# A change to a kernel

A Trainium2 kernel in raw Bass. Each change is traced through the code before it is run; then its result is given, and at the end why.

## The inputs

From the reference program:

~~~python
D_MODEL = 2048
BATCH = 1
SEQ = 256
DEPTH = 2
GRID_W = 64
CTX_LEN = 256
HEAD_DIM = 128
A_Q_HEADS = 8
A_KV_HEADS = 2
B_Q_HEADS = 8
B_KV_HEADS = 2
WINDOW = 128
ATTN_BLOCK = 128
ROPE_THETA = 10000.0
AXIS_DIM = HEAD_DIM // 2
Q_WIDTH = (A_Q_HEADS + B_Q_HEADS) * HEAD_DIM
KV_WIDTH = (A_KV_HEADS + B_KV_HEADS) * HEAD_DIM
ATTN_IN_WIDTH = Q_WIDTH + 2 * KV_WIDTH
HYENA_ORDER = 2
HYENA_IN_WIDTH = (HYENA_ORDER + 1) * D_MODEL
SHORT_CONV = 3
FILTER_EMB = 33
FILTER_HIDDEN = 64
DECAY_TARGET = 1e-2
FAST_DECAY_PCT = 0.3
SLOW_DECAY_PCT = 1.5
MAX_DECAY = math.log(DECAY_TARGET) / FAST_DECAY_PCT
MIN_DECAY = math.log(DECAY_TARGET) / SLOW_DECAY_PCT
D_FF = 4 * D_MODEL
N_MOD = 6
N_ATTN_LAYERS = (DEPTH + 1) // 2
N_HYENA_LAYERS = DEPTH // 2
EPS = 1e-6
kernel_name = 'hybrid_swa_axial_hyena_dit_block'
_drawn_inputs = setup_inputs
def setup_inputs(seed: int = 0) -> dict:
    key = jax.random.key(seed)
    ks = iter(jax.random.split(key, 40))
    def nrm(shape, scale):
        return scale * jax.random.normal(next(ks), shape, jnp.float32)
    D = D_MODEL
    NA = N_ATTN_LAYERS
    NH = N_HYENA_LAYERS
    return {
        'x': nrm((BATCH, SEQ, D), 1.0),
        'c': nrm((BATCH, D), 1.0),
        'ctx': nrm((BATCH, CTX_LEN, D), 1.0),
        'c_ctx': nrm((D,), 1.0),
        'mod_w': nrm((DEPTH, D, N_MOD * D), 0.5 * D ** -0.5),
        'mod_b': nrm((DEPTH, N_MOD * D), 0.01),
        'norm_mix_g': 1.0 + nrm((DEPTH, D), 0.02),
        'norm_mlp_g': 1.0 + nrm((DEPTH, D), 0.02),
        'attn_w_in': nrm((NA, D, ATTN_IN_WIDTH), D ** -0.5),
        'attn_w_out': nrm((NA, Q_WIDTH, D), Q_WIDTH ** -0.5),
        'attn_sink': nrm((NA, A_Q_HEADS), 1.0),
        'attn_q_norm': 1.0 + nrm((NA, HEAD_DIM), 0.02),
        'attn_k_norm': 1.0 + nrm((NA, HEAD_DIM), 0.02),
        'hy_w_in': nrm((NH, D, HYENA_IN_WIDTH), D ** -0.5),
        'hy_b_in': nrm((NH, HYENA_IN_WIDTH), 0.01),
        'hy_conv_w': nrm((NH, SHORT_CONV, HYENA_IN_WIDTH), SHORT_CONV ** -0.5),
        'hy_conv_b': nrm((NH, HYENA_IN_WIDTH), 0.01),
        'hy_f_w1': nrm((NH, FILTER_EMB, FILTER_HIDDEN), FILTER_EMB ** -0.5),
        'hy_f_b1': nrm((NH, FILTER_HIDDEN), 0.1),
        'hy_f_freq1': 1.0 + nrm((NH, FILTER_HIDDEN), 0.02),
        'hy_f_w2': nrm((NH, FILTER_HIDDEN, FILTER_HIDDEN), FILTER_HIDDEN ** -0.5),
        'hy_f_b2': nrm((NH, FILTER_HIDDEN), 0.1),
        'hy_f_freq2': 1.0 + nrm((NH, FILTER_HIDDEN), 0.02),
        'hy_f_w3': nrm((NH, FILTER_HIDDEN, HYENA_ORDER * D), FILTER_HIDDEN ** -0.5),
        'hy_skip': nrm((NH, HYENA_ORDER, D), 0.5),
        'hy_w_out': nrm((NH, D, D), D ** -0.5),
        'hy_b_out': nrm((NH, D), 0.01),
        'mlp_w1': nrm((DEPTH, D, D_FF), D ** -0.5),
        'mlp_w2': nrm((DEPTH, D_FF, D), D_FF ** -0.5),
        'final_g': 1.0 + nrm((D,), 0.02),
    }
def setup_inputs(seed=0):
    import zlib
    import numpy as np
    out = dict(_drawn_inputs(seed))
    spreads = {}
    factors = {'norm_mix_g': 2.884,
     'norm_mlp_g': 4.523,
     'attn_sink': 64.0,
     'attn_q_norm': 8.0,
     'attn_k_norm': 8.0,
     'hy_b_in': 12.164,
     'hy_conv_b': 12.977,
     'hy_f_freq1': 4.704,
     'hy_f_freq2': 5.087,
     'hy_b_out': 200.0,
     'final_g': 24.79}
    for name, (base, spread) in spreads.items():
        noise = np.random.default_rng([zlib.crc32(name.encode()), seed]).standard_normal(out[name].shape)
        drawn = base * np.exp(spread * noise) if base else spread * noise
        out[name] = jnp.asarray(drawn.astype(out[name].dtype))
    for name, factor in factors.items():
        out[name] = (out[name] * factor).astype(out[name].dtype)
    return out
~~~

## The kernel

This version passes the check below. Parts that the changes do not touch are left out, as marked.

~~~python
import math
from contextlib import ExitStack
import numpy as np
import concourse.bass as bass
from concourse import mybir
P = 128
D = 2048
TOK = 256
KB = D // P
D_FF = 4 * D
GRID_W = 64
HEAD = 128
THETA = 10000.0
WINDOW = 128
EPS = 1e-6
QSCALE = HEAD ** -0.5
HEADS = 16
A_HEADS = 8
KV_HEADS = 4
# ... lines 20 to 27 left out
UNIT_KB = 4
UNIT_COLS = 256
SLAB = 1024
RING = 4
PE_SLABS = (1, 4, 7, 10, 12, 14)
# ... lines 33 to 39 left out
ds = bass.ds
VECS = {}
# ... lines 42 to 53 stand in the diff
    swap = np.zeros((P, P), f32)
    for m in range(P):
        swap[m ^ 32, m] = 1.0
    tok = np.arange(TOK)
    inv = THETA ** (-np.arange(0, HEAD // 2, 2, dtype=f32) / f32(HEAD // 2))
    ang = np.empty((P, TOK), f32)
    for m in range(P):
        pos = (tok // GRID_W if m < HEAD // 2 else tok % GRID_W).astype(f32)
        ang[m] = pos * f32(inv[m % 32])
    sign = np.where((np.arange(P) // 32) % 2 == 0, -1.0, 1.0)[:, None]
# ... lines 64 to 71 stand in the diff
    fwd = np.concatenate([np.cos(th), -np.sin(th)], 1).reshape(2, P, 2 * NFREQ).transpose(1, 0, 2)
    n = np.arange(TOK)[None] + TOK // 2
    ph = np.pi * (np.arange(NFREQ)[:, None] + 0.5) * n / TOK
# ... lines 75 to 85 left out
def build(nc, a):
    stack = ExitStack()
    def sem(name):
        return stack.enter_context(nc.semaphore(name))
    def sb(name, shape, dt=F32, scope=None):
        return (scope or stack).enter_context(nc.sbuf_tensor(name, shape, dt))
    with stack:
# ... lines 93 to 97 left out
        silu = sb("silu", [P, 2 * KB])
        silu_e = sb("silu_e", [P, 2 * KB])
        gain = sb("gain", [P, 2 * KB])
# ... lines 101 to 111 stand in the diff
        w_lo = sb("w_lo", [P, RING, UNIT_KB, UNIT_COLS], F32R)
        slab = sb("slab", [P, RING, SLAB])
        acc = sb("acc", [P, 2, SLAB])
        lo_sum = sb("lo_sum", [P, 2, 2, TOK])
        sum_sb = sb("sum_sb", [P, 2, 2, TOK])
        with ExitStack() as early:
# ... lines 118 to 127 left out
            acc_odd = sb("acc_odd", [P, 2, SLAB], scope=s)
            rows = sb("rows", [2, SLAB], scope=s)
            sum_sq = sb("sum_sq", [P, 4, 2 * TOK], scope=s)
# ... lines 131 to 143 stand in the diff
            hm = sb("hm", [P, 2, 4, TOK], scope=s)
            sq = sb("sq", [P, 2, 4, TOK], scope=s)
            rn = [sb(n, [P, 2 * TOK], scope=s) for n in ("rn_a", "rn_r", "rn_y")]
            rn.append(rn[1])
            xc = sb("xc", [P, KB, TOK], scope=s)
# ... lines 149 to 159 stand in the diff
            h_spec = sb("h_spec", [P, 4, 512], scope=s)
            y_spec = sb("y_spec", [P, 2, 4, 256], scope=s)
            fwd = sb("fwd", [P, 2, 2 * NFREQ], scope=s)
            back = sb("back", [P, 4, TOK], scope=s)
        ps = stack.enter_context(nc.psum_tensor("ps", [P, 8, 512], F32))
        spec_dram = nc.dram_tensor("spec_dram", (8, P, 4, 512), F32, kind="Internal").ap()
# ... lines 166 to 172 stand in the diff
        in_fw, in_w1, in_feats, in_fwd0 = sem("in_fw"), sem("in_w1"), sem("in_feats"), sem("in_fwd0")
        in_rope = sem("in_rope")
# ... lines 175 to 178 left out
        slab_landed = [sem(f"slab_landed{j}") for j in range(RING)]
# ... lines 180 to 182 left out
        slabs_used, acc_ready = sem("slabs_used"), sem("acc_ready")
# ... lines 184 to 190 left out
        tables = sem("tables")
# ... lines 192 to 201 left out
        k_swapped, k_v, k_squared, kq_sums, k_spread = (sem(n) for n in (
            "k_swapped", "k_v", "k_squared", "kq_sums", "k_spread"))
# ... lines 204 to 210 stand in the diff
            "turned", "tok_ready", "z_spec", "spec_v", "y_back"))
        conv_v = [sem("conv_v0"), sem("conv_v1")]
# ... lines 213 to 218 left out
        M_Q = 0
        M_KV, M_ATT = M_Q + 8, M_Q + 12
# ... lines 221 to 225 left out
        FIN_Q, FIN_KV, FIN_ATT, FIN_OUT, FIN_MLP0 = 1, 2, 3, 4, 5
# ... lines 227 to 229 left out
        class Slabs:
            def __init__(self, layer, halves, per, m4, first_kb=0):
                self.layer, self.halves, self.per, self.m4, self.kb0 = layer, halves, per, m4, first_kb
            def each(self, i, j0, n):
                nh = len(self.halves)
                for j in range(j0, j0 + n):
                    kb = self.kb0 + i * (self.per // nh) + j // nh
                    first = isinstance(kb, int) and kb == 0
                    yield j % RING, self.m4 + i * (self.per // RING) + j // RING, kb, j % nh, self.halves[j % nh], first
        def sp_slabs(e, sl, i, j0, n):
            for slot, m4, kb, _, h, _ in sl.each(i, j0, n):
                e.wait_ge(slabs_used, 4 * m4 + slot + 1)
                e.dma_start(slab[:, slot, :], a["mod_w"][sl.layer, ds(kb * P, P), ds(h * SLAB, SLAB)]
                            ).then_inc(slab_landed[slot], 16)
# ... lines 244 to 294 left out
        def dve_slabs(e, sl, i, j0, n):
            for slot, m4, kb, ac, _, first in sl.each(i, j0, n):
                e.wait_ge(slab_landed[slot], 16 * (m4 + 1))
                scale = silu[:, ds(kb, 1)]
                if first:
                    e.tensor_scalar(acc[:, ac], slab[:, slot], scale, None, ALU.mult).then_inc(slabs_used, 1)
                else:
                    e.wait_ge(slabs_used, 4 * m4 + slot + 5 - len(sl.halves))
                    e.scalar_tensor_tensor(acc[:, ac], slab[:, slot], scale, acc[:, ac],
                                           ALU.mult, ALU.add).then_inc(slabs_used, 1)
        def dve_finish(e, fin, dests):
            e.wait_ge(mod_cols, fin + 1)
            for h in range(len(dests)):
                ins = e.tensor_reduce(mod_part[:, h], ps[:, 4 + 2 * h:6 + 2 * h, :].rearrange("p a (b k) -> p (a b) k", k=P),
                                      AX.X, ALU.add)
            ins.then_inc(mod_summed, 1)
            e.wait_ge(mod_summed, fin + 1)
            for h, at in enumerate(dests):
                ins = e.tensor_tensor(mod[:, ds(at, half)], mod_part[:, h], vec("mod_b", at, half), ALU.add)
            ins.then_inc(mod_ready, 1)
            e.wait_ge(mod_ready, fin + 2)
# ... lines 316 to 498 left out
        def dve_rsqrt(e, r, sums, n, scale, eps, out, *waits, temps=(rs_a, rs_r, rs_y, rs_t)):
            for w in waits:
                e.wait_ge(*w)
            A, R, Y, Tm = (t[:, 0:n] for t in temps)
            e.tensor_scalar(A, sums, scale, eps, ALU.mult, ALU.add).then_inc(rs_v, 1)
            e.wait_ge(rs_v, 6 * r + 1)
            e.reciprocal(R, A).then_inc(rs_v, 1)
            e.wait_ge(rs_root, r + 1)
            e.tensor_tensor(Tm, Y, Y, ALU.mult).then_inc(rs_v, 1)
            e.wait_ge(rs_v, 6 * r + 3)
            e.tensor_tensor(Tm, Tm, A, ALU.mult).then_inc(rs_v, 1)
            e.wait_ge(rs_v, 6 * r + 4)
            e.tensor_scalar(Tm, Tm, -0.5, 1.5, ALU.mult, ALU.add).then_inc(rs_v, 1)
            e.wait_ge(rs_v, 6 * r + 5)
            e.tensor_tensor(out, Y, Tm, ALU.mult).then_inc(rs_v, 1)
            e.wait_ge(rs_v, 6 * r + 6)
# ... lines 515 to 522 left out
        def dve_normalise(e, k, src, gains_ap, shift_ap, c):
# ... lines 524 to 531 left out
            for kk in range(4):
                kb = ds(4 * c + kk, 1)
                if shift_ap is None:
                    ins = e.tensor_scalar(h[:, kk], h[:, kk], gains_ap[:, kb], None, ALU.mult)
                else:
                    ins = e.tensor_scalar(h[:, kk], h[:, kk], gains_ap[:, kb], shift_ap[:, kb],
                                          ALU.mult, ALU.add)
            ins.then_inc(normed, 1)
        def dve_norm_lo(e, k, dst, c):
            e.wait_ge(norm_hi, 4 * k + c + 1)
            e.tensor_tensor(dst[:, ds(4 * c, 4), TOK:2 * TOK], norm_part(k, c),
                            dst[:, ds(4 * c, 4), 0:TOK].bitcast(F32), ALU.subtract).then_inc(norm_ready, 1)
        def act_norm_hi(e, k, dst, c):
            e.wait_ge(normed, 8 * k + 2 * c + 2)
            e.activation(dst[:, ds(4 * c, 4), 0:TOK], norm_part(k, c), ACT.Copy).then_inc(norm_hi, 1)
        def dve_gain(e, n, dst, scale_cols, g):
            e.scalar_tensor_tensor(dst, scale_cols, 1.0, g, ALU.add, ALU.mult).then_inc(gains, 1)
            e.wait_ge(gains, n)
        def mods(layer, s_):
            return mod[:, (layer * N_MOD + s_) * KB:(layer * N_MOD + s_ + 1) * KB]
        NORM_X = (0, x, gain[:, 0:KB], mods(0, 0), lat)
# ... lines 553 to 561 stand in the diff
            return Slabs(1, [2 * q_ - 1 + down], 4, M_MLP0 + 8 * q_ + 4 * down)
        def sl_hy(c):
            return Slabs(1, [7 + c], 4, M_HY + 4 * c)
        SL_HOUT = Slabs(1, [11], 4, M_HOUT)
        HB = SLAB // P
        def mod_col(layer, half_):
            return layer * N_MOD * KB + half_ * HB
# ... lines 569 to 573 left out
        def _(e):
# ... lines 575 to 577 left out
            e.dma_start(const[:], a["const"]).then_inc(in_const, 16)
            e.dma_start(fwd0[:], a["fwd"]).then_inc(in_fwd0, 16)
            e.wait_ge(started, 1)
            with e.Fori(0, 2) as cc:
                for par in range(2):
                    c = 2 * cc + par
                    for j in range(16):
# ... lines 585 to 593 left out
                        if j in (4, 7):
                            name, dst, signal = (("x", x, in_x), ("ctx", xc, in_ctx))[j // 7]
                            e.dma_start(dst[:, ds(4 * c, 4), :], a[name][:, ds(4 * c, 4), :]).then_inc(signal, 16)
            for j in range(START_RING):
                e.wait_ge(start_free[j], 4 * 2 + 1)
            sp_call(e, T_Q, 4, a["attn_w_in"], 0, 0, SL_Q)
# ... lines 600 to 607 stand in the diff
                sp_call(e, T + 4, 4, a[f"mlp_w2_{layer}"], q_ * D, 0, sl_down)
            mlp(0, T_MLP0, 0, SL_UP0, sl_mlp0(0, 1))
            with e.Fori(1, w_ff) as q_:
# ... lines 611 to 629 left out
        @block.tensor
# ... lines 631 to 637 stand in the diff
            e.wait_ge(in_feats, 16)
# ... lines 639 to 644 left out
            e.wait_ge(in_const, 16)
            def pe_slab(c, r):
                j = PE_SLABS[r]
                e.wait_ge(start_landed[j % START_RING], 16 * (2 * c + j // START_RING + 1))
                pair = silu[:].rearrange("p (w k) -> p w k", w=2)[:, :, j]
                for b in range(2):
                    mm = e.matmul(ps[0:2, 4 + b, :], pair, start_slot(j)[:, b * 512:(b + 1) * 512],
                                  start=(r == 0), stop=(r == len(PE_SLABS) - 1))
                mm.then_inc(start_free[j % START_RING], 1)
            with e.Fori(0, 2) as cc:
                for par in range(2):
# ... lines 656 to 690 left out
                    for b in range(half):
                        mm = e.transpose(ps[:, 0, 2 * b:2 * b + 2], rows[:, b * P:(b + 1) * P], ident[0:2, 0:2])
                    mm.then_inc(start_turned, 1)
            e.wait_ge(sq_summed, 10)
            for c in range(4):
                mm = e.matmul(ps[:, 1, :], ones[:], sum_sq[:, c, :], start=(c == 0), stop=(c == 3))
            mm.then_inc(square_sums, 8)
# ... lines 698 to 706 left out
            e.wait_ge(mod_ready, FIN_KV + 2)
            for h in range(KV_HEADS):
                for tb in range(4):
# ... lines 710 to 718 stand in the diff
                for c in range(4):
                    e.wait_ge(k_squared, h + 1)
                    tb = (h * 4 + c) % 8
                    mm = e.matmul(ps[:, 6, tb:tb + 1], k_sq[:, 2 * h + c // 2, (c % 2) * P:(c % 2 + 1) * P],
                                  ones[:, 0:1], start=True, stop=True)
            mm.then_inc(kq_sums, 1)
            for hp in range(4):
                e.wait_ge(k_squared, 3 + hp)
                if hp == 0:
                    e.wait_ge(rs_v, 6 * 2 + 1)
                for h in range(2):
                    for tb in range(2):
                        col = (2 * hp + h) * 2 + tb
                        mm = e.matmul(ps[:, 6, 16 + col:17 + col], k_sq[:, 2 * (hp % 2) + h, tb * P:(tb + 1) * P],
                                      ones[:, 0:1], start=True, stop=True)
                mm.then_inc(kq_sums, 1)
            e.wait_ge(rs_v, 6 * 2 + 6)
            e.wait_ge(v_ready, 4)
            for h in range(2):
                for c in range(4):
                    mm = e.matmul(ps[:, h, c * P:(c + 1) * P], rs_k[:, 4 * h + c:4 * h + c + 1].to_broadcast([P, P]),
# ... lines 740 to 780 stand in the diff
                pe_iter(e, T_OUT + i, alt, lambda j: (head_ready, 2 + HEADS))
# ... lines 782 to 798 left out
            with e.Fori(0, 4) as c:
                for k in range(3):
                    pe_iter(e, T_HY + 3 * c + k, lat, lambda j: (norm_ready, 13 + j))
                def turn(o, hf):
                    if o == 0:
                        e.wait_ge(tapped, 4 * (3 * c + 3))
                    else:
                        e.wait_ge(conv_v[hf], 6 * c + 3)
                    for tb in range(2):
                        for fb in range(2):
                            mm = e.transpose(ps[:, hf, tb * 256 + fb * P:tb * 256 + (fb + 1) * P],
                                             u[:, 0, 2 * hf + fb, tb * P:(tb + 1) * P], ident)
                    mm.then_inc(turned, 1)
# ... lines 812 to 850 left out
        def _(e):
# ... lines 852 to 859 stand in the diff
            e.activation(hid_1[:], hid_a[:], ACT.Sin).then_inc(hid_sin, 1)
            e.wait_ge(hid_v, 14)
            e.activation(hid_2[:], hid_a[:], ACT.Sin).then_inc(hid_sin, 1)
            with e.Fori(0, 4) as c:
                for o in range(2):
                    e.wait_ge(spec_stored, 16 * (2 * c + o + 1))
                    for f in range(4):
                        e.wait_ge(spec_mm, 4 * (2 * c + o) + f + 1)
                        e.activation(spec[:, f], ps[:, 2 + f % 2, :], ACT.Copy).then_inc(spec_copied, 1)
                        if f == 0:
                            for b in range(4):
                                turned_taps = ps[:, 6 + b // 2, (b % 2) * TOK:(b % 2 + 1) * TOK]
                                e.activation(turned_taps, turned_taps, ACT.Square,
                                             accum_out=tap_sums[:, ds(o * KB + 4 * c + b, 1)])
# ... lines 874 to 876 left out
                    if o == 0:
                        e.wait_ge(sq_summed, 2 * c + 2)
                        for k, (src, landed) in enumerate(((x, in_x), (xc, in_ctx))):
                            e.wait_ge(landed, 16 * (c + 1))
                            e.activation(sq[:, k], src[:, ds(4 * c, 4), :], ACT.Square).then_inc(squares, 1)
                e.activation(rows[:].rearrange("w (b n) -> w b n", b=2), ps[0:2, 4:6, :], ACT.Copy).then_inc(rows_copied, 1)
# ... lines 883 to 889 left out
            for h in range(2):
                e.wait_ge(psum_free, 2 * (T_KV + 2))
                e.activation(k_sq[:, 2 * h:2 * h + 2, :].rearrange("p a t -> p (a t)"), kt[:, 2 + h, :],
                             ACT.Square).then_inc(k_squared, 1)
            for hp in range(4):
                e.wait_ge(kq_sums, 1 if hp < 2 else hp)
                e.activation(k_sq[:, 2 * (hp % 2):2 * (hp % 2) + 2, :], q[:, A_HEADS + 2 * hp:A_HEADS + 2 * hp + 2, :],
                             ACT.Square).then_inc(k_squared, 1)
            for h in range(KV_HEADS):
                e.wait_ge(vt_turned, h + 1)
# ... lines 900 to 940 stand in the diff
                norm = NORM_MLP[layer] if prev is None else None
# ... lines 942 to 961 left out
            with e.Fori(0, 4) as c:
# ... lines 963 to 972 left out
                for hf in range(2):
                    e.wait_ge(conv_v[hf], 6 * c + 6)
                    e.activation(alt[:, ds(4 * c + 2 * hf, 2), 0:TOK], u[:, 0, 2 * hf:2 * hf + 2], ACT.Copy).then_inc(z_hi, 1)
# ... lines 976 to 984 left out
        def _(e):
            e.sem_inc(split_ready, 8)
            e.sem_inc(psum_free, 2)
            e.sem_inc(slabs_used, 4)
            for j in range(START_RING):
                e.sem_inc(start_free[j], 1)
            e.sem_inc(mod_ready, 1)
            e.sem_inc(taps_ready, 4)
# ... lines 993 to 1002 stand in the diff
            e.tensor_scalar(silu_e[:], silu_e[:], 1.0, None, ALU.add).then_inc(silu_v, 1)
            e.wait_ge(silu_v, 1)
            e.reciprocal(silu[:], silu_e[:]).then_inc(silu_v, 1)
            e.wait_ge(silu_v, 2)
            e.tensor_tensor(silu[:], silu[:], vec("c", 0, 2 * KB), ALU.mult).then_inc(silu_v, 1)
            def hidden_arg(n, b, fr):
                e.wait_ge(hid_mm, n + 1)
                e.tensor_scalar(hid_a[:], ps[0:HID, n, 0:TOK], b, fr, ALU.add, ALU.mult).then_inc(hid_v, 1)
                e.wait_ge(hid_v, 7 * n + 1)
                e.tensor_scalar(hid_k[:], hid_a[:], 1.0 / (2.0 * math.pi), MAGIC, ALU.mult, ALU.add).then_inc(hid_v, 1)
                e.wait_ge(hid_v, 7 * n + 2)
                e.tensor_scalar(hid_k[:], hid_k[:], MAGIC, None, ALU.subtract).then_inc(hid_v, 1)
                parts = [6.28125, 0.0019340515136718750]
                parts.append(2.0 * math.pi - sum(parts))
                for m, part in enumerate(parts):
                    e.wait_ge(hid_v, 7 * n + 3 + m)
                    e.scalar_tensor_tensor(hid_a[:], hid_k[:], -part, hid_a[:], ALU.mult, ALU.add).then_inc(hid_v, 1)
# ... lines 1020 to 1025 left out
            with e.Fori(0, 2) as cc:
                for par in range(2):
# ... lines 1028 to 1055 left out
                    for w in range(2):
                        ins = e.tensor_reduce(mod_part[:, w], ps[:, 4 + 2 * w:6 + 2 * w, :].rearrange(
                            "p a (b k) -> p (a b) k", k=P), AX.X, ALU.add)
                    ins.then_inc(silu_v, 1)
                    e.wait_ge(silu_v, 4 + c)
                    e.tensor_tensor(start_part[:, :, ds(half * c, half)], mod_part[:],
                                    ps[:, 0, 0:2 * half].rearrange("p (b w) -> p w b", w=2), ALU.add).then_inc(start_summed, 1)
            e.wait_ge(start_summed, 5)
            for w, dst in enumerate((mod, mod_ctx)):
                ins = e.tensor_tensor(dst[:, 0:2 * KB], start_part[:, w], vec("mod_b", 0, 2 * KB), ALU.add)
            ins.then_inc(mod_ready, 1)
            e.sem_inc(mod_summed, 1)
# ... lines 1068 to 1071 left out
            dve_gain(e, 2, gain[:, KB:2 * KB], mod_ctx[:, KB:2 * KB], vec("mix_g", 0, KB))
            r = dve_call(e, T_Q, 4, None, Queries, SL_Q, None, NORM_X)
            dve_finish(e, FIN_Q, [mod_col(0, 4), mod_col(0, 5)])
# ... lines 1075 to 1179 stand in the diff
            dve_finish(e, FIN_OUT, [mod_col(0, 7), mod_col(0, 10)])
            dve_rsqrt(e, 4, ps[:, 6, 0:TOK], TOK, 1.0 / D, EPS, rs_tok[:, 0:TOK], (square_sums, 12), temps=rn)
# ... lines 1182 to 1197 left out
            e.tensor_tensor(gate_bias[:], mods(1, 2), vec("b_out", 0, KB), ALU.mult)
# ... lines 1199 to 1281 left out
def kernel(**inputs):
# ... lines 1283 to 1288 left out
    arrays["ctx"] = feature_major(i["ctx"][0])
    arrays["vecs"] = np.ascontiguousarray(np.concatenate([
# ... lines 1291 to 1297 stand in the diff
        f_w1, i["hy_f_w2"][0], i["hy_f_b1"].T, i["hy_f_freq1"].T, i["hy_f_b2"].T, i["hy_f_freq2"].T], 1))
    arrays["w3"] = i["hy_f_w3"][0].reshape(HID, 2, D)
# ... lines 1300 to 1312 left out
~~~

## The check

Each version is built for the chip and then run in the instruction-level simulator with its race detector on. The run must end, and the outputs must be finite and agree with the reference within bounds. A version can fail by a data race, a semaphore race, a deadlock, NaN or inf, wrong values, a read of memory that it has not written, or a refusal by the build. The simulator fills memory that was never written with NaN and refuses most reads of bytes that still belong to an earlier tile.

## Change 1, to the kernel above

~~~diff
--- before.py
+++ after.py
@@ -42,12 +42,13 @@
 _at = 0
 for _name, _n in (("c", KB), ("c_ctx", KB), ("mod_b", 2 * N_MOD * KB), ("mix_g", 2 * KB), ("mlp_g", 2 * KB),
                   ("final_g", KB), ("b_in", 3 * KB), ("conv_w", 9 * KB), ("conv_b", 3 * KB), ("skip", 2 * KB),
-                  ("b_out", KB), ("q_norm", 1), ("k_norm", 1), ("sink", A_HEADS)):
+                  ("b_out", KB), ("q_norm", 1), ("k_norm", 1), ("sink", HEADS)):
     VECS[_name] = _at
     _at += _n
 N_VECS = _at
 IDENT, SWAP, N_CONST = 0, P, 2 * P
-COS, SIN, MASK, N_ROPE = 0, TOK, 2 * TOK, 3 * TOK
+COS, SIN, MASK, N_ROPE = 0, TOK, 2 * TOK, 2 * TOK + KV_HEADS * 2 * P
+NO_SINK = -1e30
 def constants():
     f32 = np.float32
     ident = np.eye(P, dtype=f32)
@@ -64,8 +65,9 @@
     q = np.arange(P)[:, None]
     k = np.arange(P)[None]
     mask = np.stack([np.where(k + P - q <= WINDOW, 0.0, -1e30), np.where(q + P - k <= WINDOW, 0.0, -1e30)], 1)
+    mask = np.concatenate([mask, mask, 0.0 * mask, 0.0 * mask], 1)
     const = np.concatenate([ident, swap], 1)
-    rope = np.concatenate([np.cos(ang), np.sin(ang) * sign, mask.reshape(P, 2 * P)], 1)
+    rope = np.concatenate([np.cos(ang), np.sin(ang) * sign, mask.reshape(P, KV_HEADS * 2 * P)], 1)
     t = np.arange(TOK)[:, None]
     f = np.arange(NFREQ)[None] + 0.5
     th = np.pi * f * t / TOK
@@ -101,11 +103,12 @@
         gate_bias = sb("gate_bias", [P, KB])
         ones = sb("ones", [P, P])
         mod_part = sb("mod_part", [P, 2, SLAB // P])
-        neg_sink = sb("neg_sink", [P, A_HEADS])
+        neg_sink = sb("neg_sink", [P, HEADS])
+        sm = sb("sm", [P, 2, 4])
         rs_a, rs_r = sb("rs_a", [P, 32]), sb("rs_r", [P, 32])
         rs_y, rs_t = sb("rs_y", [P, 32]), sb("rs_t", [P, 32])
         tap_sums = sb("tap_sums", [P, 2 * KB])
-        rs_k, rs_q = sb("rs_k", [P, 8]), sb("rs_q", [P, 16])
+        rs_k, rs_q = sb("rs_k", [P, 8]), sb("rs_q", [P, 2 * HEADS])
         rs_filter = sb("rs_filter", [P, 32])
         raw = sb("raw", [P, RING, UNIT_KB, UNIT_COLS])
         w_hi = sb("w_hi", [P, RING, UNIT_KB, UNIT_COLS], F32R)
@@ -131,13 +134,13 @@
             fwd0 = sb("fwd0", [P, 2, 2 * NFREQ], scope=s)
         with ExitStack() as mid:
             s = mid
-            probs = sb("probs", [P, 2, 512], scope=s)
+            probs = sb("probs", [P, 4, 512], scope=s)
             probs_t = sb("probs_t", [P, 2, 4, TOK], scope=s)
-            q_rot = sb("q_rot", [P, 2, TOK], scope=s)
+            k_sq = probs_t[:, 0]
+            q_rot = sb("q_rot", [P, 2, 2, TOK], scope=s)
             q_sin = sb("q_sin", [P, 2, TOK], scope=s)
-            k_sq = sb("k_sq", [P, 4, TOK], scope=s)
-            sm = sb("sm", [P, 2, 4], scope=s)
             v = sb("v", [P, KV_HEADS, 4, HEAD], scope=s)
+            v_now = sb("v_now", [P, 4, HEAD], scope=s)
         lat = sb("lat", [P, KB, 2 * TOK], F32R)
         alt = sb("alt", [P, KB, 2 * TOK], F32R)
         with ExitStack() as s:
@@ -149,11 +152,9 @@
             rs_tok = sb("rs_tok", [P, 2 * TOK], scope=s)
         with ExitStack() as s:
             rope = sb("rope", [P, N_ROPE], scope=s)
-            swap_q, swap_k = sb("swap_q", [P, P], scope=s), sb("swap_k", [P, P], scope=s)
             q = sb("q", [P, HEADS, TOK], scope=s)
             kt = sb("kt", [P, KV_HEADS, 2 * TOK], scope=s)
             vt = sb("vt", [P, KV_HEADS, 2 * TOK], scope=s)
-            cos_q, cos_k = sb("cos_q", [P, TOK], scope=s), sb("cos_k", [P, TOK], scope=s)
         with ExitStack() as s:
             u = sb("u", [P, 3, 4, TOK], scope=s)
             z_tok = sb("z_tok", [P, 2, 2, 256], scope=s)
@@ -166,7 +167,7 @@
         ident = const[:, IDENT:IDENT + P]
         swap = const[:, SWAP:SWAP + P]
         cos, sin = rope[:, COS:COS + TOK], rope[:, SIN:SIN + TOK]
-        mask = rope[:, MASK:MASK + 2 * P].rearrange("p (b k) -> p b k", b=2)
+        mask = rope[:, MASK:N_ROPE].rearrange("p (h b k) -> p h b k", h=KV_HEADS, b=2)
         def vec(name, i=0, n=1):
             return vecs[:, ds(VECS[name] + i, n)]
         in_const, in_vecs, in_x, in_ctx = sem("in_const"), sem("in_vecs"), sem("in_x"), sem("in_ctx")
@@ -204,7 +205,8 @@
         q_swapped, q_v = sem("q_swapped"), sem("q_v")
         scores, scored_v, row_max, exp_done, prob_v, probs_turned, probs_copied = (sem(n) for n in (
             "scores", "scored_v", "row_max", "exp_done", "prob_v", "probs_turned", "probs_copied"))
-        scored_w = sem("scored_w")
+        scored_w, recip_v, v_copied = sem("scored_w"), sem("recip_v"), sem("v_copied")
+        b_scaled = sem("b_scaled")
         head_out, head_hi, head_ready = sem("head_out"), sem("head_hi"), sem("head_ready")
         h_landed = sem("h_landed")
         turned, tok_ready, z_spec, spec_v, y_back = (sem(n) for n in (
@@ -553,9 +555,19 @@
         NORM_CTX = (1, xc, gain[:, KB:2 * KB], mod_ctx[:, 0:KB], alt)
         NORM_MLP = ((2, x, gain[:, 0:KB], mods(0, 3), lat), (4, x, gain[:, 0:KB], mods(1, 3), lat))
         NORM_HY = (3, x, gain[:, 0:KB], mods(1, 0), lat)
+        def after(n, k):
+            return not isinstance(n, int) or n >= k
+        def all_steps(e, step):
+            for i in range(8):
+                step(0, i)
+            with e.Fori(1, KV_HEADS - 1) as kv:
+                for i in range(8):
+                    step(kv, i)
+            for i in range(11):
+                step(KV_HEADS - 1, i, True)
         SL_Q = Slabs(0, [4, 5], 8, M_Q)
         SL_KV = Slabs(0, [6], 8, M_KV)
-        SL_ATT = [Slabs(0, [8, 9], 4, M_ATT + n, 2 * n) for n in range(8)]
+        SL_ATT = Slabs(0, [8, 9], 8, M_ATT)
         SL_OUT = Slabs(0, [7, 10], 8, M_OUT)
         SL_UP0 = Slabs(0, [11], 4, M_MLP0)
         def sl_mlp0(q_, down):
@@ -600,8 +612,8 @@
             e.wait_ge(norm_ready, 8)
             e.dma_start(rope[:], a["rope"]).then_inc(in_rope, 16)
             sp_call(e, T_KV, 2, a["attn_w_in"], 0, KV_COL, SL_KV)
-            for n in range(8):
-                sp_slabs(e, SL_ATT[n], 0, 0, 4)
+            with e.Fori(0, KV_HEADS) as kv:
+                sp_slabs(e, SL_ATT, kv, 0, 8)
             sp_call(e, T_OUT, 4, a["attn_w_out"], 0, 0, SL_OUT)
             def mlp(layer, T, q_, sl_up, sl_down):
                 sp_call(e, T, 4, a[f"mlp_w1_{layer}"], 0, q_ * D, sl_up)
@@ -631,7 +643,6 @@
         def _(e):
             e.sem_inc(units_done, 8)
             e.sem_inc(taps_mm, 4)
-            e.sem_inc(scores, 1)
             e.sem_inc(mod_cols, 1)
             e.wait_ge(started, 1)
             e.wait_ge(in_fw, 16)
@@ -710,9 +721,9 @@
                     mm = e.transpose(ps[:, h, tb * P:(tb + 1) * P], vt[:, h, tb * P:(tb + 1) * P], ident)
                 mm.then_inc(vt_turned, 1)
             for pr in range(2):
-                e.wait_ge(tables, 5)
+                e.wait_ge(b_scaled, 1 + pr)
                 for h in range(2):
-                    mm = e.matmul(ps[:, 4 + pr, h * TOK:(h + 1) * TOK], swap_k[:] if pr else swap,
+                    mm = e.matmul(ps[:, 4 + pr, h * TOK:(h + 1) * TOK], swap,
                                   kt[:, 2 * pr + h, 0:TOK], start=True, stop=True)
                 mm.then_inc(k_swapped, 1)
             for h in range(2):
@@ -740,41 +751,44 @@
                                   ident, start=True, stop=True)
             mm.then_inc(k_spread, 1)
             e.wait_ge(k_v, 6)
-            def pe_heads(kv, n, pair):
-                e.wait_ge(q_v, 3 * n + 3)
-                e.matmul(ps[:, 0, :], swap if kv < 2 else swap_q[:], q[:, ds(4 * kv + 2 * pair, 2), :],
-                         start=True, stop=True).then_inc(q_swapped, 1)
-                e.wait_ge(q_v, 3 * n + 6)
-                def score(j):
-                    e.wait_ge(exp_done, 4 * n + j + 1)
-                    e.matmul(ps[:, 1 + j % 2, :], q_rot[:, j // 2, (j % 2) * P:(j % 2 + 1) * P], kt[:, kv, :],
-                             start=True, stop=True).then_inc(scores, 1)
-                def turn(j):
-                    e.wait_ge(prob_v, 4 * n + j + 1)
-                    e.wait_ge(probs_copied, 4 * n + j + 1)
+            def swap_pair(pair):
+                if not isinstance(pair, int) or pair:
+                    e.wait_ge(q_v, 3 * pair)
+                e.matmul(ps[:, 0, :], swap, q[:, ds(2 * pair, 2), :], start=True, stop=True).then_inc(q_swapped, 1)
+            def pe_step(kv, i, last=False):
+                n = 8 * kv + i
+                if i < 8:
+                    if i % 4 == 0:
+                        e.wait_ge(q_v, 3 * (2 * kv + i // 4) + 3)
+                    if after(n, 2):
+                        e.wait_ge(exp_done, n - 1)
+                    e.matmul(ps[:, 1 + i % 2, :], q_rot[:, i // 4, i // 2 % 2, (i % 2) * P:(i % 2 + 1) * P],
+                             kt[:, ds(kv, 1), :], start=True, stop=True).then_inc(scores, 1)
+                    if i == 1:
+                        swap_pair(2 * kv + 1)
+                    if i == 5 and not last:
+                        swap_pair(2 * kv + 2)
+                if after(n, 2) and i < 10:
+                    e.wait_ge(prob_v, n - 1)
+                    if after(n, 4):
+                        e.wait_ge(probs_copied, n - 3)
                     for kc in range(4):
-                        mm = e.transpose(ps[:, 3 + j % 2, kc * P:(kc + 1) * P], probs[:, j % 2, kc * P:(kc + 1) * P], ident)
+                        mm = e.transpose(ps[:, 3 + i % 2, kc * P:(kc + 1) * P],
+                                         probs[:, (i - 2) % 4, kc * P:(kc + 1) * P], ident)
                     mm.then_inc(probs_turned, 1)
-                def values(h):
-                    e.wait_ge(probs_copied, 4 * n + 2 * h + 2 + 2)
-                    e.wait_ge(head_ready, 2 * n + h + 1)
+                if after(n, 4) and i % 2 == 0:
+                    head = 4 * kv + i // 2 - 2
+                    if i == 4:
+                        e.wait_ge(v_copied, kv + 1)
+                    e.wait_ge(probs_copied, n - 2)
+                    e.wait_ge(head_ready, head + 1)
+                    at = (i // 2) % 2
                     for kc in range(4):
-                        mm = e.matmul(ps[:, 5 + h, 0:TOK], v[:, kv, kc, :], probs_t[:, h, kc, :],
+                        mm = e.matmul(ps[:, 5 + at, 0:TOK], v_now[:, kc, :], probs_t[:, at, kc, :],
                                       start=(kc == 0), stop=(kc == 3))
                     mm.then_inc(head_out, 1)
-                score(0)
-                score(1)
-                turn(0)
-                score(2)
-                turn(1)
-                score(3)
-                values(0)
-                turn(2)
-                turn(3)
-                values(1)
-            for kv in range(KV_HEADS):
-                with e.Fori(0, 2) as pair:
-                    pe_heads(kv, 2 * kv + pair, pair)
+            swap_pair(0)
+            all_steps(e, pe_step)
             e.wait_ge(head_ready, 2 + HEADS)
             pe_finish(e, M_OUT, FIN_ATT, 2)
             with e.Fori(0, 4) as i:
@@ -852,8 +866,6 @@
             e.sem_inc(hi_ready, 8)
             e.sem_inc(lo_copied, 2)
             e.sem_inc(spec_copied, 2)
-            e.sem_inc(exp_done, 2)
-            e.sem_inc(probs_copied, 2)
             e.wait_ge(in_vecs, 16)
             e.activation(silu_e[:], vec("c", 0, 2 * KB), ACT.Exp, scale=-1.0).then_inc(silu_exp, 1)
             e.wait_ge(hid_v, 7)
@@ -900,41 +912,37 @@
                 e.activation(v[:, h].rearrange("p a d -> p (a d)"), ps[:, h, :], ACT.Copy).then_inc(v_ready, 1)
             act_root(e, 2, 8)
             act_root(e, 3, 16)
-            def act_heads(kv, n, pair):
-                def soft(j):
-                    h = 4 * kv + 2 * pair + j // 2
-                    e.wait_ge(row_max, 4 * n + j + 1)
-                    e.wait_ge(probs_turned, 4 * n + j + 1)
-                    m = sm[:, j % 2]
-                    scale = 1.0 if kv < 2 else rs_q[:, ds(2 * (h - A_HEADS) + j % 2, 1)]
-                    ins = e.activation(probs[:, j % 2, :], ps[:, 1 + j % 2, :], ACT.Exp, bias=m[:, 0:1], scale=scale,
-                                       accum_out=m[:, 1:2])
-                    if kv < 2:
-                        ins = e.activation(m[:, 2:3], vec("sink", h), ACT.Exp, bias=m[:, 0:1])
-                    ins.then_inc(exp_done, 1)
-                def copy(j):
-                    e.wait_ge(probs_turned, 4 * n + j + 1 + 2)
-                    if j % 2 == 0:
-                        e.wait_ge(head_out, 2 * n + j // 2 + 1)
-                    e.activation(probs_t[:, j // 2, :, (j % 2) * P:(j % 2 + 1) * P],
-                                 ps[:, 3 + j % 2, :].rearrange("p (k t) -> p k t", k=4), ACT.Copy).then_inc(probs_copied, 1)
-                def head(h):
-                    e.wait_ge(head_out, 2 * n + h + 1 + 2)
-                    e.activation(alt[:, ds(4 * kv + 2 * pair + h, 1), 0:TOK], ps[:, 5 + h:6 + h, 0:TOK],
-                                 ACT.Copy).then_inc(head_hi, 1)
-                soft(0)
-                soft(1)
-                copy(0)
-                soft(2)
-                copy(1)
-                soft(3)
-                head(0)
-                copy(2)
-                copy(3)
-                head(1)
-            for kv in range(KV_HEADS):
-                with e.Fori(0, 2) as pair:
-                    act_heads(kv, 2 * kv + pair, pair)
+            def act_step(kv, i, last=False):
+                n = 8 * kv + i
+                if i < 8:
+                    e.wait_ge(row_max, n + 1)
+                    if after(n, 4):
+                        e.wait_ge(probs_turned, n - 3)
+                    m = sm[:, i % 2]
+                    e.activation(probs[:, i % 4, :], ps[:, 1 + i % 2, :], ACT.Exp, bias=m[:, 0:1],
+                                 scale=rs_q[:, ds(n, 1)], accum_out=m[:, 1:2])
+                    e.activation(m[:, 2:3], vec("sink", 4 * kv + i // 2), ACT.Exp, bias=m[:, 0:1]).then_inc(exp_done, 1)
+                if after(n, 1) and i < 9:
+                    e.wait_ge(recip_v, n)
+                    p_ = probs[:, (i - 1) % 4, :]
+                    e.activation(p_, p_, ACT.Identity, scale=sm[:, (i - 1) % 2, 3:4]).then_inc(prob_v, 1)
+                if after(n, 2) and i < 10:
+                    e.wait_ge(probs_turned, n - 1)
+                    head = 4 * kv + i // 2 - 1
+                    if i % 2 == 0 and after(head, 2):
+                        e.wait_ge(head_out, head - 1)
+                    e.activation(probs_t[:, (i // 2 - 1) % 2, :, (i % 2) * P:(i % 2 + 1) * P],
+                                 ps[:, 3 + i % 2, :].rearrange("p (k t) -> p k t", k=4), ACT.Copy).then_inc(probs_copied, 1)
+                if i == 3:
+                    if after(kv, 1):
+                        e.wait_ge(head_out, 4 * kv)
+                    e.activation(v_now[:], v[:, ds(kv, 1)].rearrange("p a k d -> p (a k) d"), ACT.Copy).then_inc(v_copied, 1)
+                if (after(n, 5) and i % 2 == 1 and i < 8) or i in (9, 10):
+                    head = 4 * kv + (i - 5) // 2 + (i == 10)
+                    e.wait_ge(head_out, head + 1)
+                    at = (i // 2) % 2 if i < 10 else 1
+                    e.activation(alt[:, ds(head, 1), 0:TOK], ps[:, 5 + at:6 + at, 0:TOK], ACT.Copy).then_inc(head_hi, 1)
+            all_steps(e, act_step)
             def mlp(layer, q_, prev):
                 T = (T_MLP0, T_MLP1)[layer] + 8 * q_
                 h0, n_out = 32 * layer + 8 * q_, (OUT_M0, OUT_M1)[layer] + 8 * q_
@@ -993,10 +1001,7 @@
             e.sem_inc(sq_summed, 2)
             e.sem_inc(start_summed, 1)
             e.sem_inc(spec_stored, 16)
-            e.sem_inc(q_v, 3)
-            e.sem_inc(probs_turned, 2)
             e.sem_inc(head_ready, 2)
-            e.sem_inc(head_out, 2)
             e.sem_inc(spec_v, 6)
             e.memset(ones[:], 1.0).then_inc(started, 1)
             e.wait_ge(silu_exp, 1)
@@ -1075,105 +1080,81 @@
             dve_iter(e, T_KV, r, KeysValues(kt), 0, SL_KV)
             dve_iter(e, T_KV + 1, KeysValues(kt), KeysValues(vt), 1, SL_KV)
             dve_flush(e, T_KV + 1, KeysValues(vt))
+            dve_finish(e, FIN_KV, [mod_col(0, 6)])
             e.wait_ge(in_rope, 16)
-            e.wait_ge(in_const, 16)
             qn, kn = vec("q_norm"), vec("k_norm")
-            e.tensor_scalar(cos_q[:], cos, qn, None, ALU.mult).then_inc(tables, 1)
-            e.tensor_scalar(cos_k[:], cos, kn, None, ALU.mult).then_inc(tables, 1)
-            e.tensor_scalar(swap_q[:], swap, qn, None, ALU.mult).then_inc(tables, 1)
-            e.tensor_scalar(swap_k[:], swap, kn, None, ALU.mult).then_inc(tables, 1)
-            e.tensor_scalar(neg_sink[:], vec("sink", 0, A_HEADS), -1.0, None, ALU.mult).then_inc(tables, 1)
+            e.tensor_scalar(neg_sink[:], vec("sink", 0, HEADS), -1.0, None, ALU.mult)
+            e.memset(rs_q[:, 0:2 * A_HEADS], 1.0).then_inc(b_scaled, 1)
+            e.wait_ge(k_squared, 2)
+            e.tensor_scalar(kt[:, 2:4, :], kt[:, 2:4, :], kn, None, ALU.mult).then_inc(b_scaled, 1)
             sin_b = sin.rearrange("p (a t) -> p a t", a=1).to_broadcast([P, 2, TOK])
-            def rotate(dst, src, bank, table, done, n):
-                tb_ = table.rearrange("p (a t) -> p a t", a=1).to_broadcast([P, 2, TOK])
+            def rotate(dst, src, bank, done, n):
+                tb_ = cos.rearrange("p (a t) -> p a t", a=1).to_broadcast([P, 2, TOK])
                 e.tensor_tensor(q_sin[:], ps[:, bank, :].rearrange("p (a t) -> p a t", a=2), sin_b, ALU.mult)
                 e.tensor_tensor(dst, src, tb_, ALU.mult).then_inc(done, 1)
                 e.wait_ge(done, n + 1)
                 e.tensor_tensor(dst, dst, q_sin[:], ALU.add).then_inc(done, 1)
                 e.wait_ge(done, n + 2)
-            dve_finish(e, FIN_KV, [mod_col(0, 6)])
             e.wait_ge(k_swapped, 1)
-            rotate(kt[:, 0:2, 0:TOK], kt[:, 0:2, 0:TOK], 4, cos, k_v, 0)
+            rotate(kt[:, 0:2, 0:TOK], kt[:, 0:2, 0:TOK], 4, k_v, 0)
             dve_rsqrt(e, 2, ps[:, 6, 0:8], 8, 1.0 / HEAD, EPS, rs_k[:], (kq_sums, 1))
             e.wait_ge(k_swapped, 2)
-            rotate(kt[:, 2:4, 0:TOK], kt[:, 2:4, 0:TOK], 5, cos_k[:], k_v, 2)
-            dve_rsqrt(e, 3, ps[:, 6, 16:32], 16, 1.0 / HEAD, EPS * QSCALE * QSCALE, rs_q[:], (kq_sums, 5))
+            rotate(kt[:, 2:4, 0:TOK], kt[:, 2:4, 0:TOK], 5, k_v, 2)
+            e.wait_ge(k_squared, 6)
+            e.tensor_scalar(q[:, A_HEADS:HEADS, :], q[:, A_HEADS:HEADS, :], qn, None, ALU.mult).then_inc(b_scaled, 1)
+            dve_rsqrt(e, 3, ps[:, 6, 16:32], 16, 1.0 / HEAD, EPS * QSCALE * QSCALE, rs_q[:, 2 * A_HEADS:], (kq_sums, 5))
             e.wait_ge(rs_v, 6 * 3 + 6)
-            e.tensor_scalar(rs_q[:], rs_q[:], QSCALE, None, ALU.mult).then_inc(k_v, 1)
+            e.tensor_scalar(rs_q[:, 2 * A_HEADS:], rs_q[:, 2 * A_HEADS:], QSCALE, None, ALU.mult).then_inc(k_v, 1)
             e.wait_ge(k_spread, 1)
             for h in range(2):
                 kl, kc = kt[:, 2 + h, 0:TOK], kt[:, 2 + h, TOK:2 * TOK]
                 e.tensor_tensor(kl, kl, ps[:, h, 0:TOK], ALU.mult)
-                ins = e.scalar_tensor_tensor(kc, kc, kn, ps[:, h, TOK:2 * TOK], ALU.mult, ALU.mult)
+                ins = e.tensor_tensor(kc, kc, ps[:, h, TOK:2 * TOK], ALU.mult)
             ins.then_inc(k_v, 1)
             e.wait_ge(k_v, 6)
-            e.memset(acc[:], 0.0).then_inc(acc_ready, 1)
-            e.wait_ge(acc_ready, 4 * (16 - len(PE_SLABS)) + 1)
-            def dve_heads(kv, n, pair):
-                e.wait_ge(q_swapped, n + 1)
-                e.wait_ge(scores, 4 * n + 1)
-                hq = q[:, ds(4 * kv + 2 * pair, 2), :]
-                tb_ = (cos if kv < 2 else cos_q[:]).rearrange("p (a t) -> p a t", a=1).to_broadcast([P, 2, TOK])
+            def rotate_pair(pair, at):
+                e.wait_ge(q_swapped, pair + 1)
+                hq = q[:, ds(2 * pair, 2), :]
+                cos_b = cos.rearrange("p (a t) -> p a t", a=1).to_broadcast([P, 2, TOK])
                 e.tensor_tensor(q_sin[:], ps[:, 0, :].rearrange("p (a t) -> p a t", a=2), sin_b, ALU.mult).then_inc(q_v, 1)
-                e.tensor_tensor(q_rot[:], hq, tb_, ALU.mult).then_inc(q_v, 1)
-                e.wait_ge(q_v, 3 * n + 5)
-                e.tensor_tensor(q_rot[:], q_rot[:], q_sin[:], ALU.add).then_inc(q_v, 1)
-                def peak(j):
-                    h = 4 * kv + 2 * pair + j // 2
-                    e.wait_ge(scores, 4 * n + j + 2)
-                    m, s_ = sm[:, j % 2], ps[:, 1 + j % 2, :]
-                    if kv < 2:
-                        part = s_[:, (1 - j % 2) * P:(2 - j % 2) * P]
-                        e.tensor_tensor(part, part, mask[:, j % 2, :], ALU.add).then_inc(scored_v, 1)
-                        e.wait_ge(scored_v, 2 * (4 * n + j) + 1)
-                    else:
-                        e.sem_inc(scored_v, 1)
+                e.tensor_tensor(q_rot[:, at], hq, cos_b, ALU.mult).then_inc(q_v, 1)
+                e.wait_ge(q_v, 3 * pair + 2)
+                e.tensor_tensor(q_rot[:, at], q_rot[:, at], q_sin[:], ALU.add).then_inc(q_v, 1)
+                e.wait_ge(q_v, 3 * pair + 3)
+            def dve_step(kv, i, last=False):
+                n = 8 * kv + i
+                if i < 8:
+                    m, s_ = sm[:, i % 2], ps[:, 1 + i % 2, :]
+                    e.wait_ge(scores, n + 1)
+                    if after(n, 2):
+                        e.wait_ge(prob_v, n - 1)
+                    part = s_[:, (1 - i % 2) * P:(2 - i % 2) * P]
+                    e.tensor_tensor(part, part, mask[:, ds(kv, 1), i % 2, :], ALU.add).then_inc(scored_v, 1)
+                    e.wait_ge(scored_v, 2 * n + 1)
                     e.tensor_reduce(m[:, 3:4], s_, AX.X, ALU.max, negate=True).then_inc(scored_v, 1)
-                    e.wait_ge(scored_v, 2 * (4 * n + j) + 2)
-                    if kv < 2:
-                        e.tensor_tensor(m[:, 0:1], m[:, 3:4], neg_sink[:, ds(h, 1)], ALU.min).then_inc(row_max, 1)
-                    else:
-                        e.tensor_tensor(m[:, 0:1], m[:, 3:4], rs_q[:, ds(2 * (h - A_HEADS) + j % 2, 1)],
-                                        ALU.mult).then_inc(row_max, 1)
-                def weigh(j):
-                    m = sm[:, j % 2]
-                    e.wait_ge(exp_done, 4 * n + j + 1 + 2)
-                    if kv < 2:
-                        e.tensor_tensor(m[:, 1:2], m[:, 1:2], m[:, 2:3], ALU.add).then_inc(scored_w, 1)
-                        e.wait_ge(scored_w, 2 * (4 * n + j) + 1)
-                    else:
-                        e.sem_inc(scored_w, 1)
-                    e.reciprocal(m[:, 3:4], m[:, 1:2]).then_inc(scored_w, 1)
-                    e.wait_ge(scored_w, 2 * (4 * n + j) + 2)
-                    e.tensor_scalar(probs[:, j % 2, :], probs[:, j % 2, :], m[:, 3:4], None, ALU.mult).then_inc(prob_v, 1)
-                def head(h):
-                    e.wait_ge(head_hi, 2 * n + h + 1)
-                    at = ds(4 * kv + 2 * pair + h, 1)
-                    e.tensor_tensor(alt[:, at, TOK:2 * TOK], ps[:, 5 + h:6 + h, 0:TOK], alt[:, at, 0:TOK].bitcast(F32),
-                                    ALU.subtract).then_inc(head_ready, 1)
-                def fold(j):
-                    for slot, m4, kb, ac, _, _ in Slabs(0, [8, 9], 4, M_ATT + n, 2 * n).each(0, j, 1):
-                        e.wait_ge(slab_landed[slot], 16 * (m4 + 1))
-                        e.wait_ge(slabs_used, 4 * m4 + slot + 3)
-                        e.scalar_tensor_tensor(acc[:, ac], slab[:, slot], silu[:, ds(kb, 1)], acc[:, ac],
-                                               ALU.mult, ALU.add).then_inc(slabs_used, 1)
-                peak(0)
-                peak(1)
-                weigh(0)
-                fold(0)
-                peak(2)
-                weigh(1)
-                fold(1)
-                peak(3)
-                weigh(2)
-                fold(2)
-                head(0)
-                weigh(3)
-                fold(3)
-                head(1)
-            for kv in range(KV_HEADS):
-                with e.Fori(0, 2) as pair:
-                    dve_heads(kv, 2 * kv + pair, pair)
+                    e.wait_ge(scored_v, 2 * n + 2)
+                    e.scalar_tensor_tensor(m[:, 0:1], m[:, 3:4], rs_q[:, ds(n, 1)], neg_sink[:, ds(4 * kv + i // 2, 1)],
+                                           ALU.mult, ALU.min).then_inc(row_max, 1)
+                if after(n, 1) and i < 9:
+                    m = sm[:, (i - 1) % 2]
+                    e.wait_ge(exp_done, n)
+                    e.tensor_tensor(m[:, 1:2], m[:, 1:2], m[:, 2:3], ALU.add).then_inc(scored_w, 1)
+                    e.wait_ge(scored_w, n)
+                    e.reciprocal(m[:, 3:4], m[:, 1:2]).then_inc(recip_v, 1)
+                if i == 2:
+                    rotate_pair(2 * kv + 1, 1)
+                if i == 6 and not last:
+                    rotate_pair(2 * kv + 2, 0)
+                if i < 8:
+                    dve_slabs(e, SL_ATT, kv, i, 1)
+                if (after(n, 5) and i % 2 == 1 and i < 8) or i in (9, 10):
+                    head = 4 * kv + (i - 5) // 2 + (i == 10)
+                    e.wait_ge(head_hi, head + 1)
+                    at = (i // 2) % 2 if i < 10 else 1
+                    e.tensor_tensor(alt[:, ds(head, 1), TOK:2 * TOK], ps[:, 5 + at:6 + at, 0:TOK],
+                                    alt[:, ds(head, 1), 0:TOK].bitcast(F32), ALU.subtract).then_inc(head_ready, 1)
+            rotate_pair(0, 0)
+            all_steps(e, dve_step)
             r = dve_call(e, T_OUT, 4, None, lambda i: Gated(G1, i, OUT_0), SL_OUT,
                          (FIN_ATT, [mod_col(0, 8), mod_col(0, 9)]))
             dve_flush(e, T_OUT + 3, r)
@@ -1291,7 +1272,7 @@
         columns(i["c"]), columns(i["c_ctx"]), columns(i["mod_b"]), columns(i["norm_mix_g"]), columns(i["norm_mlp_g"]),
         columns(i["final_g"]), columns(i["hy_b_in"]), columns(i["hy_conv_w"]), columns(i["hy_conv_b"]),
         columns(i["hy_skip"]), columns(i["hy_b_out"]), columns(i["attn_q_norm"]), columns(i["attn_k_norm"]),
-        np.broadcast_to(i["attn_sink"], (P, A_HEADS))], 1))
+        np.broadcast_to(i["attn_sink"], (P, A_HEADS)), np.full((P, HEADS - A_HEADS), NO_SINK, np.float32)], 1))
     f_w1 = np.zeros((HID, HID), np.float32)
     f_w1[:FILTER_EMB] = i["hy_f_w1"][0]
     arrays["f_w"] = np.ascontiguousarray(np.concatenate([
~~~

### Trace

**Step 1. The hunks.**
- Vecs: `sink` widens to HEADS. `N_ROPE` grows to 512 + 1024 columns. `NO_SINK` is new.
- Constants: the mask becomes four kv groups, the last two zero.
- SBUF, outer: `neg_sink` 16 columns, `sm` moved out, `rs_q` 32 columns.
- SBUF, mid: `probs` 4 slots, `q_rot` 2 pairs, `k_sq` an alias of `probs_t[:, 0]`, `v_now` new. `swap_q`, `swap_k`, `cos_q` and `cos_k` go.
- Semaphores: `recip_v`, `v_copied`, `b_scaled` are new. Pre-increments of `scores`, `exp_done`, `probs_copied`, `q_v`, `probs_turned`, `head_out` go; `head_ready` keeps 2.
- SP: one `SL_ATT` with per=8 under a Fori.
- PE, ACT, DVE: per-pair attention becomes a skewed pipeline, n = 8·kv + i, through `all_steps`. Softmax scaling moves to ACT.
- DVE preparation: norm gains multiply kt and q directly; `dve_finish(FIN_KV)` moves up; the acc memset goes.

**Step 2. Space and overlap.** Mid in bytes: probs 8192, probs_t 8192, q_rot 4096, q_sin 2048, v 8192, v_now 2048; the sum is 32768. `lat`, allocated after mid closes, is 16·512·4 = 32768, so if it reuses mid's start, mid ends where lat ends and does not reach alt. Rope grows 3 KiB and four removed tables give 3 KiB back. q moves up 2 KiB, over the last quarter of hm and all of sq/rn_a/rn_r/rn_y; kt and vt move over xc. Those belong to the norms; the lines that order q's writes against the context norm are partly left out, though the old q already covered half of hm, all of sq, rn_a and rn_r. The rope DMA now fills 6 KiB, still inside the 8 KiB hm, behind `e.wait_ge(norm_ready, 8)`. Outer growth is about 160 bytes; no total can be formed.

**Step 3. Gains on k and q.** Is kt scaled while ACT squares it? `e.wait_ge(k_squared, 2)` precedes the scale, and ACT's first two squares read exactly `kt[:, 2 + h]`. PE's swap for pr=1 waits for `b_scaled` 2. The first increment, on the memset, follows `neg_sink` on the same queue and releases pr=0. Raw sums still feed the norm, and `swap` of a scaled k equals `swap_k` of a raw one. The context half is scaled too, so dropping kn from its last product is right. q waits for `k_squared` 6, meaning all four q squares. ACT's hp=3 square needs `kq_sums` 3, which PE reaches after `rs_v` 13; DVE has issued that in rsqrt 2, and `act_root(e, 2, 8)` follows ACT's squares. No cycle appears.

**Step 4. k_sq inside probs_t.** PE reads k_sq for the last time before `kq_sums` 5, which DVE awaits in rsqrt 3 before `k_v` 6. ACT's first write to probs_t comes after `row_max`, downstream of that.

**Step 5. First trips.** PE: swap_pair(0), then n=0 waits for `q_v` 3, which `rotate_pair(0, 0)` gives. DVE n=0: `scores` 1, mask, max, `row_max` 1. ACT n=0: exp and sink, `exp_done` 1. At n=1 PE scores bank 2 and swaps pair 1 after `q_v` 3; DVE peaks, then waits for `exp_done` 1 and sets `recip_v` 1; ACT scales probs slot 0, `prob_v` 1. At n=2 PE waits for `exp_done` 1 before overwriting bank 1, then for `prob_v` 1, and transposes into bank 3. DVE peak 2 waits for `prob_v` 1, so `sm` column 3 is free. ACT copies after `probs_turned` 1. At n=4 PE waits for `probs_copied` 1 before bank 3, then for 2 and `v_copied` 1, and head 0 goes to bank 5. At n=5 ACT waits for `head_out` 1 and DVE for `head_hi` 1; both engines issued their row maximum and reciprocal earlier in the step, so neither starves the other.

**Step 6. A middle trip, kv=1, i=0, n=8.** Transpose of subtile 6 reads slot (−2)%4 = 2, and 6%4 = 2. PE's head is 4+0−2 = 2 in bank 5, waiting for `probs_copied` 6 and `head_ready` 3; with the pre-increment 2, that is one head drained, head 0, the previous user of bank 5. ACT's copy belongs to head 3, slot (−1)%2 = 1, waiting for `head_out` 2, so head 1's read of that slot is over. At i=3 ACT refills `v_now` after `head_out` 4, and head 3 was the last to read the old group. PE uses it from i=4 under `v_copied` 2.

**Step 7. q_rot and bank 0.** Does the rotation at i=6 overwrite half 0 too early? DVE has waited for `scores` 8kv+7 there, beyond the four scores reading half 0. At i=2, half 1's readers ended in the previous kv. Bank 0 is rewritten only after `q_v` 3·pair, the end of the previous rotation.

**Step 8. sm and probs on ACT.** Exp n writes `m[:, 1:2]`; its reader is reciprocal n−2, and ACT awaited `recip_v` n−1 the step before. The in-place Identity reads what ACT wrote, ordered through `exp_done` to `recip_v`. The Trainium skill says same-engine writes are not made visible by program order alone; here the chain supplies the wait. Slot reuse needs `probs_turned` n−3, the transpose of n−4.

**Step 9. Last trip.** i=8 scales 31; i=9 turns and copies 31 and drains head 14; i=10 computes head 15 in bank 6 after `probs_copied` 32 and `head_ready` 16. The final count is 18 = 2 + HEADS. No swap is left unconsumed, since both sides test `last`.

**Step 10. Slabs.** For kv=0, j=0 and 1 have kb = 0, so `tensor_scalar` initialises both acc halves without the memset. kb runs to 3·4+3 = 15. Waits: `slabs_used` s+3 means slab s−2 done; SP's s+1 means s−4 done.

**Step 11. Values and operands.** rs_q column n is 2·head + block, 1.0 for A and column 16 on for B. B's sink −1e30 gives `neg_sink` 1e30, so min keeps −max·scale, and the sink exponential is 0. `mask[:, ds(kv, 1), i % 2, :]` is [P,1,128] beside a [P,128] `part`; the element order agrees, but whether the builder insists on equal ranks is not shown. For matmul, differing ranks already appear in swap of q. PSUM carries one DVE input there, mask being SBUF, as the Trainium skill's page "PSUM — Partial Sum Buffer" requires.

**Step 12. Weighing.** Every traced count agrees. Riskiest new access is the shared `v_now`, closed by `e.wait_ge(head_out, 4 * kv)` and `e.wait_ge(v_copied, kv + 1)`. The residual doubts are the rank of the mask operand and the unseen order around q's moved bytes. The forecast is a pass.

Verdict before the run: it passes the check (chance of passing: 79 in 100).

### Result

The version passed the check.

## Why change 1 passed

A near version deadlocked:

~~~text
DeadlockException: Deadlock detected!
simulate(): machine quiescent with 55 timeline(s) still parked — deadlock:
  core 0 I-13032: parked on SemWait { wait: SyncWait { sync_type: semaphore, id: 96, ant_name: Some("barrier_Pool_Activation_PE_DVE_SP_gather"), wait_mode: sem_ge_imm, wait_value: Some(4), wait_reg: None }, receive_overhead_ns: 8 }
  core 0 I-13118: parked on SemWait { wait: SyncWait { sync_type: semaphore, id: 128, ant_name: Some("slabs_used"), wait_mode: sem_ge_reg, wait_value: None, wait_reg: Some("SP_tmp_756") }, receive_overhead_ns: 0 }
[cut]
~~~

From that version to this one:

~~~diff
--- before.py
+++ after.py
@@ -1081,4 +1081,5 @@
             dve_iter(e, T_KV + 1, KeysValues(kt), KeysValues(vt), 1, SL_KV)
             dve_flush(e, T_KV + 1, KeysValues(vt))
+            dve_finish(e, FIN_KV, [mod_col(0, 6)])
             e.wait_ge(in_rope, 16)
             qn, kn = vec("q_norm"), vec("k_norm")
@@ -1087,6 +1088,4 @@
             e.wait_ge(k_squared, 2)
             e.tensor_scalar(kt[:, 2:4, :], kt[:, 2:4, :], kn, None, ALU.mult).then_inc(b_scaled, 1)
-            e.wait_ge(k_squared, 6)
-            e.tensor_scalar(q[:, A_HEADS:HEADS, :], q[:, A_HEADS:HEADS, :], qn, None, ALU.mult).then_inc(b_scaled, 1)
             sin_b = sin.rearrange("p (a t) -> p a t", a=1).to_broadcast([P, 2, TOK])
             def rotate(dst, src, bank, done, n):
@@ -1097,5 +1096,4 @@
                 e.tensor_tensor(dst, dst, q_sin[:], ALU.add).then_inc(done, 1)
                 e.wait_ge(done, n + 2)
-            dve_finish(e, FIN_KV, [mod_col(0, 6)])
             e.wait_ge(k_swapped, 1)
             rotate(kt[:, 0:2, 0:TOK], kt[:, 0:2, 0:TOK], 4, k_v, 0)
@@ -1103,4 +1101,6 @@
             e.wait_ge(k_swapped, 2)
             rotate(kt[:, 2:4, 0:TOK], kt[:, 2:4, 0:TOK], 5, k_v, 2)
+            e.wait_ge(k_squared, 6)
+            e.tensor_scalar(q[:, A_HEADS:HEADS, :], q[:, A_HEADS:HEADS, :], qn, None, ALU.mult).then_inc(b_scaled, 1)
             dve_rsqrt(e, 3, ps[:, 6, 16:32], 16, 1.0 / HEAD, EPS * QSCALE * QSCALE, rs_q[:, 2 * A_HEADS:], (kq_sums, 5))
             e.wait_ge(rs_v, 6 * 3 + 6)
~~~

The easiest place to break was the gain applied to q: `e.wait_ge(k_squared, 6)` in DVE's stream. The first two `k_squared` increments are the k squares. The sixth is ACT's square at hp=3, which waits for `kq_sums` 3. PE must therefore have passed `e.wait_ge(mod_ready, FIN_KV + 2)` and, at hp=0, `e.wait_ge(rs_v, 6 * 2 + 1)`, which is 13. Both come from DVE: the first from `dve_finish(e, FIN_KV, [mod_col(0, 6)])`, the second from `dve_rsqrt(e, 2, ...)`.

The passing version issues both before the wait for 6. The near version waited for 6 ahead of both, so DVE, ACT and PE waited in a ring. From the code, moving `dve_finish` alone would still have left the rs_v 13 edge (not run).

The near run's message shows a wait on `slabs_used` and a barrier, not `k_squared`. The likely link is that the stalled DVE stops consuming slabs, so SP parks on `slabs_used`. The deciding rule comes from the code: an engine's queue is in order, so a wait placed ahead of the instruction that feeds it never ends.

On a chip. No chip run of this version is shown, and a pass in the simulator leaves that open.

The trace in hindsight. The forecast was right. Step 3 decided it, following `k_squared` 6 through `kq_sums` 3 to rs_v 13. It left out the other edge, `mod_ready` 4 from `dve_finish(FIN_KV)`, whose move step 1 only listed.

Step 2, "Outer growth is about 160 bytes": the shapes give 32 for `vecs`, 32 for `neg_sink`, 32 for `sm` and 64 for `rs_q`, 160 in all.

Step 5, "both engines issued their row maximum and reciprocal": only DVE issues those; ACT issues the exponentials, the scaling and the copy.

The other counts hold on recount. The pass settles the mask operand's rank for the builder and, in the simulator, the order around q's moved bytes, which step 2 left to unseen lines.

To carry over. When a change adds a wait to one engine's queue, follow the awaited count back through the other engines' waits, and check that every increment this same engine owes that chain is issued before the new wait.
